# A change to a kernel

A Trainium2 kernel in Tile. Each change is traced through the code before it is run; then its result is given, and at the end why.

## The inputs

From the reference program:

~~~python
D_MODEL = 1024
BATCH = 1
SEQ = 512
DEPTH = 1
DEC_BATCH = 1
DEC_SEQ = 1024
PAST_LEN = 128
GRID_W = 64
HEAD_DIM = 64
RMS_EPS = 1e-6
NEG_INF = -1e30
NA_HEADS = 8
NA_WIN_ROWS = 8
NA_WIN_COLS = 16
NA_COL_BLOCK = 16
NA_KEY_COLS = NA_COL_BLOCK + NA_WIN_COLS
DIFF_HEADS = 4
DIFF_Q_BLOCK = 128
DIL_PAIRS = ((128, 1), (512, 4), (2048, 16))
DIL_GROUPS = 3
DIL_HEADS = 4
DIL_Q_BLOCK = 64
A_W = NA_HEADS * HEAD_DIM
B_QK = DIFF_HEADS * 2 * HEAD_DIM
B_W = DIFF_HEADS * 2 * HEAD_DIM
C_QKV = DIL_GROUPS * DIL_HEADS * HEAD_DIM
C_W = DIL_HEADS * HEAD_DIM
N_BRANCH = 3
IN_SPLITS = (A_W, A_W, A_W, A_W, B_QK, B_QK, B_W, B_W, C_QKV, C_QKV, C_QKV, C_W, N_BRANCH * D_MODEL)
IN_WIDTH = 4 * A_W + 2 * B_QK + 2 * B_W + 3 * C_QKV + C_W + N_BRANCH * D_MODEL
kernel_name = 'hybrid_natten_diff_dilated_encoder'
_drawn_inputs = setup_inputs
def setup_inputs(seed: int = 0) -> dict:
    key = jax.random.key(seed)
    ks = jax.random.split(key, 13)
    f32 = jnp.float32
    nrm = lambda k_, shape: jax.random.normal(k_, shape, dtype=f32)
    return {
        'x_prompt': nrm(ks[0], (BATCH, SEQ, D_MODEL)),
        'x_sample': nrm(ks[1], (DEC_BATCH, DEC_SEQ, D_MODEL)),
        'g_norm': 1.0 + 0.05 * nrm(ks[2], (DEPTH, D_MODEL)),
        'w_in': nrm(ks[3], (DEPTH, D_MODEL, IN_WIDTH)) * D_MODEL ** -0.5,
        'b_gate': 0.1 * nrm(ks[4], (DEPTH, N_BRANCH, D_MODEL)),
        'rpb': 0.1 * nrm(ks[5], (DEPTH, NA_HEADS, 2 * NA_WIN_ROWS - 1, 2 * NA_WIN_COLS - 1)),
        'lam_qk': 0.1 * nrm(ks[6], (DEPTH, 4, HEAD_DIM)),
        'g_diff': 1.0 + 0.05 * nrm(ks[7], (DEPTH, 2 * HEAD_DIM)),
        'w_br_a': nrm(ks[8], (DEPTH, A_W, D_MODEL)) * A_W ** -0.5,
        'w_br_b': nrm(ks[9], (DEPTH, B_W, D_MODEL)) * B_W ** -0.5,
        'w_br_c': nrm(ks[10], (DEPTH, C_W, D_MODEL)) * C_W ** -0.5,
        'w_out': nrm(ks[11], (DEPTH, D_MODEL, D_MODEL)) * D_MODEL ** -0.5,
        'g_final': 1.0 + 0.05 * nrm(ks[12], (D_MODEL,)),
    }
def setup_inputs(seed=0):
    import zlib
    import numpy as np
    out = dict(_drawn_inputs(seed))
    spreads = {}
    factors = {'b_gate': 5.637, 'rpb': 8.0, 'g_diff': 4.317}
    for name, (base, spread) in spreads.items():
        noise = np.random.default_rng([zlib.crc32(name.encode()), seed]).standard_normal(out[name].shape)
        drawn = base * np.exp(spread * noise) if base else spread * noise
        out[name] = __import__('jax').numpy.asarray(drawn.astype(out[name].dtype))
    for name, factor in factors.items():
        out[name] = (out[name] * factor).astype(out[name].dtype)
    return out
~~~

## The kernel

This version passes the check below. Parts that the changes do not touch are left out, as marked.

~~~python
from contextlib import ExitStack
import numpy as np
import concourse.bass as bass
import concourse.tile as tile
from concourse import mybir
F32 = mybir.dt.float32
F32R = mybir.dt.float32r
BF16 = mybir.dt.bfloat16
AF = mybir.ActivationFunctionType
OP = mybir.AluOpType
PSUM = bass.MemoryType.PSUM
DRAM = bass.MemoryType.DRAM
BIG = 1e30
EPS = 1e-6
D = 1024
INW = 9728
NTOK = 1536
QA, KA, VA, ZA = 0, 512, 1024, 1536
QB, KB, VB, ZB = 2048, 2560, 3072, 3584
QC, KC, VC, ZC, GL = 4096, 4864, 5632, 6400, 6656
SLOPE_B = [2.0 ** (-2 * (h + 1)) for h in range(4)]
KSTART = (0, 8, 24, 32)
# ... lines 23 to 27 left out
    def band(rel, ok, slope, dil):
        t = -slope * (dil * np.abs(rel)).astype(np.float32)
        return np.where(ok, t, np.float32(-BIG)).astype(np.float32) * np.float32(8)
# ... lines 31 to 53 left out
def rows(a, off, dims):
    return bass.AP(tensor=a.tensor, offset=a.offset + off, ap=[list(d) for d in dims])
class Buf:
    def __init__(self, prog, tag, shape, dtype, name):
        self.prog, self.tag, self.shape, self.dtype, self.name = prog, tag, list(shape), dtype, name
        self.free = int(np.prod(shape[1:]))
        self.seq = self.slot = self.real = None
        self.left = 0
        self.acc, self.last = [], []
class View:
    def __init__(self, buf, ap, chain=()):
        self.buf, self.ap, self.chain = buf, ap, chain
    def _next(self, ap, step):
        return View(self.buf, ap, self.chain + (step,))
    def __getitem__(self, idx):
        return self._next(self.ap[idx], lambda r: r[idx])
    def rearrange(self, pat, **kw):
        return self._next(self.ap.rearrange(pat, **kw), lambda r: r.rearrange(pat, **kw))
    def bitcast(self, dt):
        return self._next(self.ap, lambda r: r.bitcast(dt))
    def rows(self, off, dims):
        return self._next(rows(self.ap, off, dims), lambda r: rows(r[:], off, dims))
    def real(self):
        r = self.buf.real
        for f in self.chain:
            r = f(r)
        return r if self.chain else r[:]
    def size(self):
        n = 1
        for _, k in self.ap.ap[1:]:
            n *= k
        return n
    def box(self):
        off, dims = self.ap.offset, [list(d) for d in self.ap.ap]
        if self.buf.tag in ("dram",):
            return 0, 1, off, off + sum(s * (n - 1) for s, n in dims) + 1
        f = self.buf.free
        p0, f0 = off // f, off % f
        return p0, p0 + dims[0][1], f0, f0 + sum(s * (n - 1) for s, n in dims[1:]) + 1
def overlap(a, b):
    return a[0] < b[1] and b[0] < a[1] and a[2] < b[3] and b[2] < a[3]
def inside(a, b):
    return b[0] <= a[0] and a[1] <= b[1] and b[2] <= a[2] and a[3] <= b[3]
# ... lines 97 to 100 left out
    def __init__(self, prog, name, real):
        self.prog, self.name, self.real = prog, name, real
    def __getattr__(self, meth):
        def call(*args, **kw):
            self.prog.record(self, meth, args, kw)
        return call
class Program:
# ... lines 108 to 125 left out
    def template(self, shape, dtype):
        key = (tuple(shape), str(dtype))
        if key not in self.templates:
            self.templates[key] = self.scratch.dram_tensor(f"t{len(self.templates)}", list(shape), dtype,
                                                           kind="Internal").ap()
        return self.templates[key]
    def tile(self, tag, shape, dtype, name=None):
        b = Buf(self, tag, shape, dtype, name or tag)
        if tag in self.nseq:
            b.seq = self.nseq[tag]
            self.nseq[tag] += 1
        else:
            self.statics.append(b)
        return View(b, self.template(shape, dtype))
    def any(self, *ways):
        op = self.record(*ways[0])
        op.ways = [(e.name, m, ar, k, self.price(e.name, m, ar, k)) for e, m, ar, k in ways]
# ... lines 143 to 188 left out
    def operands(self, args, kw):
        outs = [kw["out"]] if "out" in kw else [args[0]]
        if kw.get("accum_out") is not None:
            outs.append(kw["accum_out"])
        ins = [x for x in list(args) + list(kw.values()) if isinstance(x, View) and all(x is not o for o in outs)]
        return outs, ins
    def price(self, eng, meth, args, kw):
# ... lines 196 to 212 left out
        if eng == "ACT":
            src = args[1].buf.tag in PSUM_TAGS
            return n * 0.000833 + (0.051 if src else 0.094) + 0.093 * (len(views) - 2), LAT, 0
        if eng == "DVE":
            psum = any(v.buf.tag in PSUM_TAGS for v in views)
# ... lines 218 to 227 left out
    def order(self):
# ... lines 229 to 240 left out
        def offer(o):
            if len(o.ways) == 1:
                load[o.eng] += o.cost
            for w in o.ways:
                heapq.heappush(ready[w[0]], (o.prio, o.idx, o))
# ... lines 246 to 250 left out
        def can(o):
# ... lines 252 to 257 left out
            for t, seqs in tags.items():
                if sorted(seqs) != list(range(nxt[t], nxt[t] + len(seqs))) or used[t] + len(seqs) > self.caps[t][1]:
                    return False
            for c, n in classes.items():
# ... lines 262 to 267 left out
        def way(o, e):
            return next(w for w in o.ways if w[0] == e)
        def better(o, e):
            mine = now + load[e] + way(o, e)[4][0]
            return any(w[0] != e and max(busy[w[0]], now) + load[w[0]] + w[4][0] < mine - eps for w in o.ways)
# ... lines 273 to 347 left out
    def emit(self, pools, static_pool, dram_pool):
        order = self.order()
        for b in self.statics:
            p = dram_pool if b.tag == "dram" else static_pool
            b.real = p.tile(b.shape, b.dtype, name=b.name, tag=f"{b.name}_{id(b)}")
        engs = {"SP": self.nc.sync, "ACT": self.nc.scalar, "DVE": self.nc.vector, "POOL": self.nc.gpsimd,
                "PE": self.nc.tensor}
        def val(x):
            return x.real() if isinstance(x, View) else x
        for o in order:
            for b in o.first:
# ... lines 359 to 361 left out
                b.real = pools[c][b.slot].tile(b.shape, b.dtype, tag=c, name=b.name)
            IDS.append((self.nc.next_id(), o))
            getattr(engs[o.eng], o.meth)(*[val(x) for x in o.args], **{k: val(x) for k, x in o.kw.items()})
LAT = 0.3
AHEAD = 600
SE = ["P"] * 4
LE = ["P", "D", "P", "D", "D", "D", "D"]
RESERVE = {"e": 2}
HS_AT = 25
DIRECT = 1
P_AT = list(range(12))
S_AT = [12 + 2 * i for i in range(12)]
SLOTS = {"k9": (2, 9216), "k8": (11, 8192), "k4": (15, 4096), "k2": (18, 2048), "k1": (3, 1024), "b": (8, 2048)}
CAPS = {"tab": ("k9", 2), "x": ("k9", 1), "wo9": ("k9", 1), "ybl": ("k9", 1), "tpl": ("k9", 1),
        "th": ("k8", 10), "v": ("k8", 1), "f": ("k8", 2), "fs": ("k8", 1), "p01": ("k8", 2), "yh": ("k8", 4), "wo8": ("k8", 3),
        "tp": ("k4", 7), "tl": ("k4", 4), "xp": ("k4", 4), "raw": ("k4", 3), "qk": ("k4", 7), "e": ("k4", 3),
        "stg": ("k4", 2), "vp": ("k4", 2), "gf": ("k4", 1), "pre": ("k4", 4), "yl": ("k8", 2), "ych": ("k4", 7),
        "wol": ("k4", 4), "mh": ("k4", 2), "ml": ("k4", 2), "mr": ("k4", 2), "xt": ("k4", 3),
        "tpb": ("k2", 6), "ws": ("k2", 3), "wh": ("k2", 3), "wl": ("k2", 3), "c": ("k2", 5),
        "pt": ("k2", 3), "ft": ("k2", 2), "y": ("k2", 2), "bb": ("k2", 2), "stp": ("k2", 2),
        "ycl": ("k2", 3), "yraw": ("k4", 4), "g": ("k2", 8), "mb": ("k2", 2), "wb": ("k1", 3)}
for _t, (_n, _w) in {"rstd": (2, 1), "ss": (2, 1), "ss2": (3, 2), "st": (4, 4), "cz": (4, 2), "stb": (4, 6),
                     "czb": (4, 4), "ssb": (4, 2), "st2": (2, 32), "s2n": (2, 32), "st1": (2, 32), "cmb": (1, 96),
                     "ff": (1, 32)}.items():
    SLOTS["s_" + _t] = (_n, 4 * _w)
    CAPS[_t] = ("s_" + _t, _n)
PSUM_TAGS = {"p": 2, "s": 3, "t": 2, "o": 1}
for _t, _n in PSUM_TAGS.items():
    CAPS[_t] = ("b", _n)
def build(ctx, tc, a):
    nc = tc.nc
    pg = Program(tc, nc, SLOTS, CAPS)
    act, dve, pool, pe = pg.act, pg.dve, pg.pool, pg.pe
    dma = pg.sync.dma_start
    def static(shape, name):
        return pg.tile("static", shape, F32, name)
    def load(dst, src, off, dims):
        dma(dst, src.rows(off, dims) if isinstance(src, View) else rows(src, off, dims))
    def pt_tile():
        return pg.tile("pt", [128, 512], F32)
    def small(n, tag):
        return pg.tile(tag, [128, n], F32)
    def copy(dst, src, scale=None, engines="AD"):
        ways = []
        if "A" in engines:
            ways.append((act, "activation", (dst, src, AF.Copy), {} if scale is None else {"scale": scale}))
        if "D" in engines and scale is None:
            ways.append((dve, "tensor_copy", (dst, src), {}))
        elif "D" in engines:
            ways.append((dve, "tensor_scalar", (dst, src, scale, None), {"op0": OP.mult}))
        pg.any(*ways)
    def tt(dst, x, y, op, engines="DP"):
        pg.any(*[({"D": dve, "P": pool}[e], "tensor_tensor", (dst, x, y), {"op": op}) for e in engines])
    def split(hi, lo, x, scale=None, psum=False, lo_on="DP"):
        copy(hi, x, scale)
        if scale is None:
            tt(lo, x, hi.bitcast(F32), OP.subtract, "D" if psum else lo_on)
        else:
            dve.scalar_tensor_tensor(lo, x, scale, hi.bitcast(F32), op0=OP.mult, op1=OP.subtract)
    ident = static([128, 128], "ident")
    dma(ident, a["c_ident"])
    mhalf = static([128, 4], "mhalf")
    pool.memset(mhalf, -0.5)
# ... lines 425 to 427 left out
    E = pg.tile("dram", [8, 48, 15, 32], F32, "E")
    YG = [pg.tile("dram", [10, 128, 512], F32, f"YG{i}") for i in range(3)]
    MG = [pg.tile("dram", [8, 128, 512], F32, f"MG{i}") for i in range(3)]
    def preamble():
        load(bg, a["b_gate"], 0, [[1, 128], [1024, 3], [128, 8]])
        load(gd, a["g_diff"], 0, [[1, 128], [1, 1]])
        lq = pg.tile("pre", [128, 4, 64], F32)
        load(lq, a["lam_qk"], 0, [[0, 128], [64, 4], [1, 64]])
        dve.tensor_scalar(bg, bg, 0.5, None, op0=OP.mult)
        dve.tensor_scalar(gd, gd, 0.8, None, op0=OP.mult)
        ls = static([128, 2], "ls")
        lt = pg.tile("pre", [128, 2, 64], F32)
        for i in range(2):
            dve.tensor_tensor_reduce(out=lt[:, i], in0=lq[:, 2 * i], in1=lq[:, 2 * i + 1], scale=1.0,
                                     scalar=0.0, op0=OP.mult, op1=OP.add, accum_out=ls[:, i:i + 1])
        act.activation(ls, ls, AF.Exp)
        dve.scalar_tensor_tensor(neglam, ls[:, 1:2], -0.2, ls[:, 0:1], op0=OP.add, op1=OP.subtract)
        fill = pg.tile("pre", [128, 480], F32)
        pool.memset(fill, -8 * BIG)
        for i in range(3):
            dma(E.rows(480 * i, [[1440, 128], [1, 480]]), fill, group="E")
        rp = pg.tile("pre", [120, 31], F32)
        load(rp, a["rpb"], 0, [[31, 120], [1, 31]])
        dve.tensor_scalar(rp, rp, 8.0, None, op0=OP.mult)
        R8 = pg.tile("dram", [8, 15, 31], F32, "R8")
        dma(R8.rows(0, [[31, 120], [1, 31]]), rp)
        def part(k):
            for ct, c in ((k // 4, 4 * (k % 4) + i) for i in range(4)):
                qc = (0, 16, 48)[ct] + c
                ks = (0, 8, 32)[ct]
                qs = min(max(qc - 8, 0), 48)
                dma(E[:, ct * 16 + c, :, qs - ks:qs - ks + 16],
                    R8[:, :, qs - qc + 15:qs - qc + 31], group="Ew")
        return part
    def rstd(ss):
        r = small(1, "rstd")
        pool.tensor_scalar(r, ss, 1.0 / D, EPS, op0=OP.mult, op1=OP.add)
        pool.tensor_tensor(r, r, mhalf[:, 0:1], op=OP.pow)
        return r
    xs = {"p": rows(a["x_prompt"], 0, [[D, 512], [1, D]]), "s": rows(a["x_sample"], 0, [[D, 1024], [1, D]])}
    def load_gf(src):
        g = pg.tile("gf", [128, D], F32)
        load(g, src, 0, [[0, 128], [1, D]])
        return g
    def hprep(s):
        x = xs[s]
        n = 256 if s == "p" else 512
        gf = load_gf(a["g_norm"])
        T = {}
        if n == 256:
            t12 = pg.tile("tpl", [128, 2, 4, n], F32R)
            lo = {"t1": t12[:, 0], "t2": t12[:, 1]}
        if n == 256:
            T["b01"] = pg.tile("p01", [128, 4, n], F32R), pg.tile("p01", [128, 4, n], BF16)
        for k in ("b00", "b10", "b11", "t2", "t3", "t1", "t4"):
            hi = pg.tile("tp" if n == 256 else "th", [128, 4, n], F32R)
            if k not in ("t1", "t2", "t3"):
                l = pg.tile("tpb" if n == 256 else "tl", [128, 4, n], BF16)
            elif n == 512:
                l = pg.tile("th", [128, 4, n], F32R)
            elif k == "t3":
                l = [pg.tile("tpb", [128, 2, n], F32R) for _ in range(2)]
            else:
                l = lo[k]
            T[k] = hi, l
        yield T
        for t in range(n // 128):
            f = pg.tile("f" if n == 256 else "fs", [128, 4, 4, 128], F32)
            if n == 256:
                x2 = [pg.tile("xp", [128, D], F32) for _ in range(2)]
            else:
                x2 = pg.tile("x", [128, 2, D], F32)
                x2 = [x2[:, 0], x2[:, 1]]
            for c in range(2):
                r0 = n * c + 128 * t
                xc = x2[c]
                dma(xc, x[r0:r0 + 128])
                sq = pg.tile("ft", [128, 512], F32)
                s2 = small(2, "ss2")
                act.activation(sq, xc[:, :512], AF.Square, accum_out=s2[:, 0:1])
                sq = pg.tile("ft", [128, 512], F32)
                dve.tensor_tensor_reduce(out=sq, in0=xc[:, 512:], in1=xc[:, 512:], scale=1.0, scalar=0.0,
                                         op0=OP.mult, op1=OP.add, accum_out=s2[:, 1:2])
                ss = small(1, "ss")
                dve.tensor_tensor(ss, s2[:, 0:1], s2[:, 1:2], op=OP.add)
                r = rstd(ss)
                dve.scalar_tensor_tensor(xc, xc, r, gf, op0=OP.mult, op1=OP.mult)
                for k in range(2):
                    transpose4(f[:, 2 * c + k].rearrange("p k t -> p (k t)"),
                               [xc[:, 512 * k + 128 * i:512 * k + 128 * i + 128] for i in range(4)])
            f00, f10, f01, f11 = (f[:, i] for i in range(4))
            def put(k, src):
                c = slice(128 * t, 128 * t + 128)
                hi, lo = T[k]
                if isinstance(lo, list):
                    for i in range(2):
                        split(hi[:, 2 * i:2 * i + 2, c], lo[i][:, :, c], src[:, 2 * i:2 * i + 2])
                else:
                    split(hi[:, :, c], lo[:, :, c], src)
            yield
            put("b00", f00)
            put("b10", f10)
            put("b11", f11)
            if n == 256:
                put("b01", f01)
            tt(f00, f01, f00, OP.subtract)
            tt(f01, f11, f01, OP.subtract)
            tt(f11, f11, f00, OP.subtract)
            yield
            put("t2", f11)
            put("t3", f01)
            put("t1", f00)
            tt(f10, f11, f10, OP.subtract)
            put("t4", f10)
            yield
    def split_w(raw, lo_on="DP", half=True):
        n = raw.ap.ap[1][1]
        wh = pg.tile("wh", [128, 4, 128], F32R)[:, :n]
        wl = pg.tile("wl", [128, 4, 128], F32R)[:, :n]
        split(wh, wl, raw, lo_on=lo_on)
        ws = [wh, wl, wh]
        if half:
            ws[2] = pg.tile("wb", [128, 4, 128], BF16)[:, :n]
            copy(ws[2], raw)
        return [[w[:, k] for k in range(n)] for w in ws]
    def mm3(ps, w, xh, xl):
        n = len(xh)
        for k in range(n):
            pe.matmul(ps, w[0][k], xh[k], start=k == 0, stop=False)
        for k in range(n):
            pe.matmul(ps, w[1][k], xh[k], start=False, stop=False)
        for k in range(n):
            pe.matmul(ps, w[2][k], xl[k], start=False, stop=k == n - 1)
    def strassen(col, T, n, put, direct):
        raw = []
        for k in range(2):
            r = pg.tile("raw", [128, 4, 256], F32)
            load(r, a["w_in"], col + 512 * k * INW, [[INW, 128], [128 * INW, 4], [1, 256]])
            raw.append(r)
        a0, a1 = (raw[k][:, :, :128] for k in range(2))
        b0, b1 = (raw[k][:, :, 128:] for k in range(2))
        if direct:
            for i, (w0, w1) in enumerate(((a0, a1), (b0, b1))):
                w = [x + y for x, y in zip(split_w(w0), split_w(w1))]
                c = pg.tile("c", [128, 512], F32)
                for j in range(2):
                    ps = pg.tile("p", [128, 512], F32)[:, :n]
                    mm3(ps, w, *[[T[f"b{k // 4}{j}"][x][:, k % 4] for k in range(8)] for x in range(2)])
                    copy(c[:, n * j:n * j + n], ps)
                put(i, 0, c)
            return
        def ws(x, y, op, on):
            s = pg.tile("ws", [128, 4, 128], F32)
            tt(s, x, y, op, on)
            return s
        def mul(x, q, on):
            hi, lo = T[q]
            w = split_w(x, on, q not in ("t1", "t2", "t3"))
            ps = pg.tile("p", [128, 512], F32)[:, :n]
            mm3(ps, w, [hi[:, k] for k in range(4)],
                [lo[k // 2][:, k % 2] if isinstance(lo, list) else lo[:, k] for k in range(4)])
            return ps
        ct, left = {}, [2, 2]
        def out(i, j):
            if n == 512:
                return pg.tile("c", [128, n], F32)
            if i not in ct:
                ct[i] = pg.tile("c", [128, 2, n], F32)
            return ct[i][:, j]
        def done(i, j, c):
            left[i] -= 1
            if n == 512:
                put(i, j, c)
            elif left[i] == 0:
                put(i, 0, ct[i].rearrange("p a b -> p (a b)"))
        s1 = ws(b0, b1, OP.add, SE[0])
        s2 = ws(s1, a0, OP.subtract, SE[1])
        c00 = out(0, 0)
        p = mul(a0, "b00", LE[0])
        copy(c00, p)
        s3 = ws(a0, b0, OP.subtract, SE[2])
        c01 = out(0, 1)
        p = mul(s2, "t2", LE[1])
        tt(c01, p, c00, OP.add, "D")
        s4 = ws(a1, s2, OP.subtract, SE[3])
        p = mul(a1, "b10", LE[2])
        tt(c00, p, c00, OP.add, "D")
        done(0, 0, c00)
        c10 = out(1, 0)
        p = mul(s3, "t3", LE[3])
        tt(c10, p, c01, OP.add, "D")
        c11 = out(1, 1)
        p = mul(s1, "t1", LE[4])
        tt(c11, p, c10, OP.add, "D")
        done(1, 1, c11)
        tt(c01, p, c01, OP.add, "D")
        p = mul(b1, "t4", LE[5])
        tt(c10, c10, p, OP.subtract, "D")
        done(1, 0, c10)
        p = mul(s4, "b11", LE[6])
        tt(c01, p, c01, OP.add, "D")
        done(0, 1, c01)
    U = {s: [pg.tile("dram", [nb, 128, 512], F32, f"U{s}{i}") for i in range(INW // 128)]
         for s, nb in (("p", 1), ("s", 2))}
    def project(s, col, T, direct=False):
        n = 256 if s == "p" else 512
        def put(i, j, c):
            if col >= GL:
                k = (col - GL) // 128 + i
                act.activation(c, c, AF.Tanh, scale=0.5, bias=bg[:, k // 8, k % 8:k % 8 + 1])
            dma(U[s][col // 128 + i][j], c)
        strassen(col, T, n, put, direct)
    def fetch(s, col, L):
        if L == 512:
            t = pg.tile("stp", [128, 512], F32)
            dma(t, U[s][col // 128][0])
        else:
            t = pg.tile("stg", [128, 1024], F32)
            dma(t.rearrange("p (b t) -> p b t", b=2), U[s][col // 128].rearrange("b p t -> p b t"))
        return t
    def nat(t, p0=0, p1=128):
        return t[p0:p1]
    def cls(t, p0=0, p1=128):
        return t[p0:p1].rearrange("p (c j m) -> p c j m", c=4, j=4)
    def src_view(x, view, p0=0, p1=128):
        return x[p0:p1].rearrange("p (m j c) -> p c j m", j=4, c=4) if view is cls else x[p0:p1]
    def pieces(x, view, L):
        if view != "blk":
            return [(lambda t, p0, p1: src_view(t, view, p0, p1), lambda t, p0, p1: view(t, p0, p1))]
        return [(lambda t, p0, p1, s=s: t[p0:p1, s:s + 512].rearrange("p (r b c) -> p b r c", b=4, c=16),
                 lambda t, p0, p1, s=s: t[p0:p1, s:s + 512].rearrange("p (b r c) -> p b r c", b=4, c=16))
                for s in range(0, L, 512)]
    def qk_tiles(n, L, dt=F32R):
        if L == 1024:
            return [pg.tile("qk", [128, 1024], dt) for _ in range(n)]
        out = []
        while len(out) < n:
            t = pg.tile("qk", [128, 2, 512], dt)
            out += [t[:, 0], t[:, 1]]
        return out[:n]
    def q_tiles(x, L, view, scale=None):
        q = qk_tiles(2, L)
        for f, g in pieces(x, view, L):
            for j in range(2):
                s, d = 64 * j, 64 - 64 * j
                split(g(q[j], s, s + 64), g(q[j], d, d + 64), f(x, s, s + 64), scale)
        return q
    def k_tiles(x, L, view):
        kh = qk_tiles(2, L)
        kl = qk_tiles(1, L)[0]
        for j in range(2):
            s, d = 64 * j, 64 - 64 * j
            for f, g in pieces(x, view, L):
                split(g(kh[j], s, s + 64), g(kl, s, s + 64), f(x, s, s + 64))
                copy(g(kh[j], d, d + 64), f(x, s, s + 64))
        return kh, kl
    def v_tile(L):
        return pg.tile("v", [128, 16, 128], F32) if L == 1024 else pg.tile("vp", [128, 8, 128], F32)
    def flat(v):
        return v.rearrange("p a c -> p (a c)")
    def transpose4(dst, srcs):
        ps = pg.tile("t", [128, 512], F32)
        for i, s in enumerate(srcs):
            pe.transpose(ps[:, 128 * i:128 * i + 128], s, ident)
        n = 128 * len(srcs)
        copy(dst, ps[:, :n])
    def z_tile(s, col, b):
        y = pg.tile("y", [128, 512], F32)
        dma(y, U[s][col // 128][b])
        t = pg.tile("ft", [128, 512], F32)
        act.activation(t, y, AF.Tanh, scale=0.5)
        dve.scalar_tensor_tensor(y, t, 1.0, y, op0=OP.add, op1=OP.mult)
        return y
    def e_tile():
        return pg.tile("e", [128, 1024], F32)
    def store_yg(s, b, chunk, y):
        dma(YG[b if s == "p" else 1 + b][chunk], y)
    def qk_scores(pss, q, kh, kl, qv, kv):
        for j in range(2):
            pe.matmul(pss[j], qv(q[j]), kv(kh[j]), start=True, stop=False)
        for j in range(2):
            s = slice(64 * j, 64 * j + 64)
            pe.matmul(pss[j], qv(q[j])[s], kv(kl)[s], start=False, stop=True)
    def transposed(es, n):
        if n <= 256:
            pt = pt_tile()
            transpose4(pt[:, :2 * n], [ej[:, 128 * i:128 * i + 128] for ej in es for i in range(n // 128)])
            return pt[:, :n], pt[:, n:2 * n]
        out = []
        for ej in es:
            out.append(pt_tile())
            transpose4(out[-1][:, :n], [ej[:, 128 * i:128 * i + 128] for i in range(n // 128)])
        return out
    def pv(dst, vs, pts):
        n = len(vs)
        for i in range(n):
            for j in range(2):
                s = slice(64 * j, 64 * j + 64)
                pe.matmul(dst[s], vs[i][:, s], pts[j][i], start=i == 0, stop=i == n - 1)
    def softmax_e(e, ps, bias, scale, st):
        dve.tensor_tensor_reduce(out=e, in0=ps, in1=bias, scale=scale, scalar=3e38,
                                 op0=OP.add, op1=OP.min, accum_out=st[:, 0:1])
        act.activation(e, e, AF.Exp, scale=-1.0, bias=st[:, 0:1], accum_out=st[:, 1:2])
    def mixer_a(sq, u, L):
        nh = L // 512
        nk = 12 if nh == 2 else 8
        n = nk * 32
        c0 = 128 * u
        tb = []
        for j in range(2):
            h = 2 * u + j
            t_ = pg.tile("tab", [128, 2304], F32)
            if nh == 2:
                pool.memset(t_, -8 * BIG)
            t = t_[:, :nh * 3 * nk * 32].rearrange("p (s c k) -> p s c k", s=nh, c=3)
            for s in range(nh):
                for r8 in range(8):
                    r = 8 * s + r8
                    rs = min(max(r - 4, 0), 8 * nh - 8)
                    k0 = rs - 4 * s
                    load(t[16 * r8:16 * r8 + 16, s, :, 32 * k0:32 * k0 + 256], E,
                         h * 48 * 480 + (rs - r + 7) * 32, [[480, 16], [16 * 480, 3], [1, 256]])
            tb.append(t)
        q = q_tiles(fetch(sq, QA + c0, L), L, "blk")
        kh, kl = k_tiles(fetch(sq, KA + c0, L), L, nat)
        v = v_tile(L)
        x = fetch(sq, VA + c0, L)
        for b in range(nh):
            sv = x[:, 512 * b:512 * b + 512].rearrange("p (r c) -> p r c", c=64)
            for g in range(2):
                vt = pg.tile("ft", [128, 512], F32)
                for cb in range(2 * g, 2 * g + 2):
                    copy(vt[:, 256 * (cb % 2):256 * (cb % 2) + 256].rearrange("p (r c) -> p r c", c=32),
                         sv[:, :, KSTART[cb]:KSTART[cb] + 32])
                transpose4(flat(v[:, 8 * b + 4 * g:8 * b + 4 * g + 4]),
                           [vt[:, 128 * i:128 * i + 128] for i in range(4)])
        for s in range(nh):
            o = pg.tile("o", [128, 512], F32)
            y = z_tile(sq, ZA + c0, s)
            for cb in range(4):
                ct = (0, 1, 1, 2)[cb]
                e = e_tile()
                st = small(4, "st")
                cz = small(2, "cz")
                pss = [pg.tile("s", [128, 512], F32)[:, :n] for _ in range(2)]
                qk_scores(pss, q, kh, kl, lambda t: t[:, 512 * s + 128 * cb:512 * s + 128 * cb + 128],
                          lambda t: t.rearrange("p (r c) -> p r c", c=64)[:, 4 * s:4 * s + nk, KSTART[cb]:KSTART[cb] + 32])
                es = [e[:, 512 * j:512 * j + n] for j in range(2)]
                for j in range(2):
                    softmax_e(es[j], pss[j], tb[j][:, s, ct], -0.125, st[:, 2 * j:2 * j + 2])
                    dve.reciprocal(cz[:, j:j + 1], st[:, 2 * j + 1:2 * j + 2])
                    dve.tensor_scalar(es[j], es[j], cz[:, j:j + 1], None, op0=OP.mult)
                pts = transposed(es, n)
                m = nk // 4
                pv(o[:, 128 * cb:128 * cb + 128],
                   [v[:, 8 * ((s + i) // 2) + 2 * cb + (s + i) % 2] for i in range(m)],
                   [[pt[:, 128 * i:128 * i + 128] for i in range(m)] for pt in pts])
            yv = y.rearrange("p (r b c) -> p b r c", b=4, c=16)
            dve.tensor_tensor(yv, o.rearrange("p (b r c) -> p b r c", b=4, c=16), yv, op=OP.mult)
            store_yg(sq, s, u, y)
    dist = {}
    def mixer_b(sq, u, L):
        nh = L // 512
        c0 = 128 * u
        if sq not in dist:
            dist[sq] = pg.tile("tab", [128, 2304], F32)[:, :1920]
            dma(dist[sq], a["c_dist"])
        q = q_tiles(fetch(sq, QB + c0, L), L, nat, 0.125 / SLOPE_B[u])
        kh, kl = k_tiles(fetch(sq, KB + c0, L), L, nat)
# ... lines 797 to 800 left out
        for i in range(L // 128):
# ... lines 802 to 804 left out
            elif i % 2:
                pair = pg.tile("tab", [128, 2, 1024], F32)
# ... lines 807 to 809 left out
            if i % 4 == 0:
                y = z_tile(sq, ZB + c0, i // 4)
            st = small(6, "stb")
            es = []
            for hf in range(nh):
                pss = [pg.tile("s", [128, 512], F32) for _ in range(2)]
# ... lines 816 to 818 left out
                for m in range(2):
                    dve.tensor_tensor_reduce(
                        out=pair[m][:, 512 * hf:512 * hf + 512], in0=pss[m], in1=dist[sq][:, x0:x0 + 512],
                        scale=-SLOPE_B[u], scalar=3e38 if hf == 0 else st[:, m:m + 1],
                        op0=OP.add, op1=OP.min, accum_out=st[:, 2 * hf + m:2 * hf + m + 1])
            for m in range(2):
                e = pair[m]
                nm = st[:, m:m + 1] if nh == 1 else st[:, 2 + m:3 + m]
                act.activation(e[:, :L], e[:, :L], AF.Exp, scale=-1.0, bias=nm, accum_out=st[:, 4 + m:5 + m])
                es.append(e)
            cz = small(4, "czb")
            dve.reciprocal(cz[:, 0:2], st[:, 4:6])
            dve.scalar_tensor_tensor(cz[:, 2:3], st[:, 4:5], cz[:, 1:2], neglam, op0=OP.mult, op1=OP.mult)
            w = es[0]
            dve.scalar_tensor_tensor(w[:, :L], es[1][:, :L], cz[:, 2:3], w[:, :L], op0=OP.mult, op1=OP.add)
            o = pg.tile("o", [128, 512], F32)
# ... lines 835 to 840 left out
            on = pt_tile()
            ss = small(2, "ssb")
            act.activation(on[:, :128], o[:, :128], AF.Copy)
            act.activation(on[:, 128:256], on[:, :128], AF.Square, scale=cz[:, 0:1], accum_out=ss[:, 0:1])
            pool.tensor_scalar(ss[:, 1:2], ss[:, 0:1], 1.0 / 128, EPS, op0=OP.mult, op1=OP.add)
            pool.tensor_tensor(ss[:, 1:2], ss[:, 1:2], mhalf[:, 0:1], op=OP.pow)
            pool.tensor_tensor(ss[:, 0:1], ss[:, 1:2], cz[:, 0:1], op=OP.mult)
            dve.tensor_scalar(on[:, :128], on[:, :128], ss[:, 0:1], None, op0=OP.mult)
            ot = pg.tile("t", [128, 512], F32)
            pe.transpose(ot[:, :128], on[:, :128], ident)
            c = 128 * (i % 4)
            dve.scalar_tensor_tensor(y[:, c:c + 128], ot[:, :128], gd, y[:, c:c + 128], op0=OP.mult, op1=OP.mult)
            if i % 4 == 3:
                store_yg(sq, i // 4, 4 + u, y)
    def dilated(sq, u, L):
        g1 = 128 * u + 256
        g2 = 128 * u + 512
        T = L // 128
        n4 = L // 4
        nch = n4 // 128
        t2 = pg.tile("tab", [128, 2304], F32)[:, :2 * (T // 4) * (n4 + 128)].rearrange("p (j s k) -> p j s k", j=2, s=T // 4)
        for j in range(2):
            dma(t2[:, j] if T == 8 else t2[:, j, 0], a["c_cs" if T == 8 else "c_cp"][2 * u + j])
        v = v_tile(L)
        for gi, g in enumerate((g1, g2)):
            x = fetch(sq, VC + g, L)
            vt = qk_tiles(1, L, F32)[0]
            copy(cls(vt), src_view(x, cls))
            for t4 in range(T // 4):
                transpose4(flat(v[:, T * gi + 4 * t4:T * gi + 4 * t4 + 4]),
                           [vt[:, 512 * t4 + 128 * i:512 * t4 + 128 * i + 128] for i in range(4)])
        q4 = q_tiles(fetch(sq, QC + g1, L), L, cls)
        kh, kl = k_tiles(fetch(sq, KC + g1, L), L, cls)
        qk16 = pg.tile("tab" if L == 1024 else "qk", [128, 2, L], F32)
# ... lines 875 to 877 left out
        O2 = qk_tiles(1, L, F32)[0]
        st = small(32, "st2")
        for t in range(T):
            c, hf = t // nch, t % nch
            if t % 4 == 0:
                o = pg.tile("o", [128, 512], F32)
            e = e_tile()
            pss = [pg.tile("s", [128, 512], F32) for _ in range(2)]
# ... lines 886 to 892 left out
            for j in range(2):
                k = 4 * t + 2 * j
                softmax_e(es[j], pss[j][:, :n], t2[:, j, hf], -0.125, st[:, k:k + 2])
            pts = transposed(es, n)
            pv(o[:, 128 * (t % 4):128 * (t % 4) + 128], [v[:, c * nch + i] for i in range(nch)] + [v[:, T + t]],
               [[pt[:, 128 * i:128 * i + 128] for i in range(nch + 1)] for pt in pts])
            if t % 4 == 3:
                m = L // 16
                nc_ = 512 // n4
                c0 = (t // 4) * nc_
                act.activation(O2[:, :L].rearrange("p (m j c) -> p c j m", j=4, c=4)[:, c0:c0 + nc_],
                               o.rearrange("p (c j m) -> p c j m", c=nc_, j=4), AF.Copy)
        S2 = pg.tile("dram", [1024, 4], F32, "S2")
        span = L // 16
        sv = st[:, :4 * T].rearrange("p (c h f) -> p c h f", c=4, f=4)
        for j in range(4):
            p0, hf = (span * j) % 128, (span * j) // 128
            dma(S2.rows(16 * j, [[64, span], [4, 4], [1, 4]]), sv[p0:p0 + span, :, hf], group="S2")
        s2n = small(32, "s2n")
        load(s2n[:, :4 * T].rearrange("p (t f) -> p t f", f=4), S2, 0, [[4, 128], [512, T], [1, 4]])
        return O2, s2n
    def mixer_c(sq, u, L, O2, s2n):
        T = L // 128
        c0 = 128 * u
        t1 = pg.tile("tab", [128, 2304], F32)[:, :512].rearrange("p (j k) -> p j k", j=2)
        for j in range(2):
            dma(t1[:, j], a["c_c1"][2 * u + j])
        v = v_tile(L)
        x = fetch(sq, VC + c0, L)
        ps = pg.tile("t", [128, 512], F32)
# ... lines 923 to 933 left out
        O1 = qk_tiles(1, L, F32)[0]
        s1 = small(32, "st1")
        for t in range(T):
            if t % 4 == 0:
                o = pg.tile("o", [128, 512], F32)
# ... lines 939 to 943 left out
            pss = [pg.tile("s", [128, 512], F32)[:, :n] for _ in range(2)]
            qk_scores(pss, q, kh, kl, lambda x: x[:, 128 * t:128 * t + 128], lambda x: x[:, k0:k1])
            es = [e[:, 512 * j:512 * j + n] for j in range(2)]
            for j in range(2):
                k = 4 * t + 2 * j
                softmax_e(es[j], pss[j], t1[:, j, x0:x0 + n], -0.125, s1[:, k:k + 2])
            nr = [cuts[i + 1] - cuts[i] for i in range(2)]
            if nr == [128, 128]:
                pts = transposed(es, n)
            else:
                pps = pg.tile("t", [128, 512], F32)
# ... lines 955 to 963 left out
            if t % 4 == 3:
                act.activation(O1[:, 512 * (t // 4):512 * (t // 4) + 512], o, AF.Copy)
        v1 = s1[:, :4 * T].rearrange("p (t j f) -> p f j t", j=2, f=2)
        v2 = s2n[:, :4 * T].rearrange("p (t j f) -> p f j t", j=2, f=2)
        w = small(96, "cmb")
        wv = w[:, :12 * T].rearrange("p (f j t) -> p f j t", f=6, j=2)
        dve.tensor_tensor(wv[:, 0], v1[:, 0], v2[:, 0], op=OP.min)
        dve.tensor_tensor(wv[:, 1], wv[:, 0], v1[:, 0], op=OP.subtract)
        dve.tensor_tensor(wv[:, 2], wv[:, 0], v2[:, 0], op=OP.subtract)
        act.activation(w[:, 2 * T:6 * T], w[:, 2 * T:6 * T], AF.Exp)
        dve.tensor_tensor(wv[:, 3], wv[:, 1], v1[:, 1], op=OP.mult)
        dve.tensor_tensor(wv[:, 4], wv[:, 2], v2[:, 1], op=OP.mult)
        dve.tensor_tensor(wv[:, 3], wv[:, 3], wv[:, 4], op=OP.add)
        dve.reciprocal(w[:, 8 * T:10 * T], w[:, 6 * T:8 * T])
        f = small(32, "ff")
        dve.tensor_tensor(f[:, :2 * T], w[:, 2 * T:4 * T], w[:, 8 * T:10 * T], op=OP.mult)
        dve.tensor_tensor(f[:, 2 * T:4 * T], w[:, 4 * T:6 * T], w[:, 8 * T:10 * T], op=OP.mult)
        ps = pg.tile("t", [128, 512], F32)
        pe.transpose(ps[:4 * T, :128], f[:, :4 * T], ident)
        fr = pt_tile()
        dve.tensor_copy(fr[:4 * T, :128], ps[:4 * T, :128])
        FD = pg.tile("dram", [32, 128], F32, "FD")
        dma(FD[:4 * T], fr[:4 * T, :128])
        for b in range(L // 512):
            y = z_tile(sq, ZC + c0, b)
            B = [pg.tile("bb", [128, 512], F32) for _ in range(2)]
            for g in range(2):
                for j in range(2):
                    load(B[g][64 * j:64 * j + 64], FD, (2 * g + j) * L + 512 * b, [[0, 64], [1, 512]])
            sl = slice(512 * b, 512 * b + 512)
            tt(B[0], B[0], O1[:, sl], OP.mult)
            tt(B[1], B[1], O2[:, sl], OP.mult)
            tt(B[0], B[0], B[1], OP.add)
            tt(y, B[0], y, OP.mult)
            store_yg(sq, b, 8 + u, y)
    def merge():
        yg = {}
        def load_y(t, br, his, los):
            k0, n = {"c": (8, 2), "b": (4, 4), "a": (0, 4)}[br]
            yg[t, br] = [], []
            for k in range(n):
                yg[t, br][0].append(his[k])
                yg[t, br][1].append(los[k])
                if k % 2 == 0:
                    r = pg.tile("yraw", [128, 2, 512], F32)
                    dma(r, YG[t][k0 + k:k0 + k + 2].rearrange("c p t -> p c t"))
                split(his[k], los[k], r[:, k % 2])
        def chunks(tag, n, dt):
            x = pg.tile(tag, [128, n, 512], dt)
            return [x[:, k] for k in range(n)]
        for t in range(3):
            load_y(t, "c", chunks("ych", 2, F32R), chunks("ycl", 2, BF16))
        lo = chunks("ybl", 8, BF16)
        for t in range(2):
            load_y(t, "b", chunks("ych", 2, F32R) + chunks("ych", 2, F32R), lo[4 * t:4 * t + 4])
        hi = chunks("yh", 4, F32R)
        lo2 = chunks("yl", 8, BF16)
        load_y(2, "b", hi, lo2[:4])
        hi = chunks("yh", 4, F32R)
        lo = chunks("yl", 8, BF16)
        load_y(0, "a", hi, lo[:4])
        load_y(1, "a", chunks("yh", 4, F32R), lo[4:])
        load_y(2, "a", chunks("yh", 4, F32R), lo2[4:])
        for d2 in range(4):
# ... lines 1028 to 1031 left out
            for br, n in (("c", 2), ("b", 4), ("a", 4)):
                raw[br] = pg.tile("raw", [128, 4, 256], F32)
                load(raw[br][:, :n], a["w_br_" + br], 256 * d2, [[D, 128], [128 * D, n], [1, 256]])
            for i in range(2):
                d = 2 * d2 + i
                acc, w = {}, {}
                def term(br, t):
# ... lines 1039 to 1042 left out
                    g = pg.tile("g", [128, 512], F32)
                    dma(g, U["p"][gate][0] if t == 0 else U["s"][gate][t - 1])
                    pb = pg.tile("s", [128, 512], F32)
                    mm3(pb, w[br], *yg[t, br])
                    dve.scalar_tensor_tensor(g, g, 1.0, pb, op0=OP.add, op1=OP.mult)
                    if t in acc:
                        tt(acc[t], acc[t], g, OP.add)
                    else:
                        acc[t] = g
                    if br == "a":
                        dma(MG[t][d], acc[t])
                if d < 7:
                    for br in "cba":
# ... lines 1056 to 1062 left out
    def prep_wo(n):
        for k in range(2):
            raw = pg.tile("mr", [128, 4, 256], F32), pg.tile("mr", [128, 4, 256], F32)
            hi = pg.tile("wo9" if n == k == 0 else "wo8", [128, 4, 512], F32R)
            lo = pg.tile("wol", [128, 4, 512], BF16)
            for i in range(2):
                load(raw[i], a["w_out"], 512 * n + 256 * i + 512 * k * D, [[D, 128], [128 * D, 4], [1, 256]])
                split(hi[:, :, 256 * i:256 * i + 256], lo[:, :, 256 * i:256 * i + 256], raw[i])
            wo[n, k] = hi, lo
    def out_load(t):
        r = pg.tile("mr", [128, 8, 128], F32)
        dma(r, MG[t // 4].rows(128 * (t % 4), [[512, 128], [128 * 512, 8], [1, 128]]))
        mh = pg.tile("mh", [128, 8, 128], F32R)
        ml = pg.tile("ml", [128, 8, 128], F32R)
        mb = pg.tile("mb", [128, 8, 128], BF16)
        split(mh, ml, r)
        copy(mb, mh.bitcast(F32))
        x = xs["p"][128 * t:128 * t + 128] if t < 4 else xs["s"][128 * (t - 4):128 * (t - 4) + 128]
        xt = pg.tile("xt", [128, D], F32)
        dma(xt, x)
        return (mh, ml, mb), xt, small(2, "ss2")
    def out_half(st, n):
        m, xt, s2 = st
        p_ = pg.tile("s", [128, 512], F32)
        i = 0
        for mx, wx in ((0, 0), (1, 0), (2, 1)):
            for k in range(8):
                pe.matmul(p_, m[mx][:, k], wo[n, k // 4][wx][:, k % 4], start=i == 0, stop=i == 23)
                i += 1
        xv = xt[:, 512 * n:512 * n + 512]
        dve.scalar_tensor_tensor(xv, p_, 0.25, xv, op0=OP.mult, op1=OP.add)
        sq = pg.tile("ft", [128, 512], F32)
        act.activation(sq, xv, AF.Square, accum_out=s2[:, n:n + 1])
    def out_end(t, st, gf):
        m, xt, s2 = st
        yo = a["y_p"][128 * t:128 * t + 128] if t < 4 else a["y_s"][128 * (t - 4):128 * (t - 4) + 128]
        ss = small(1, "ss")
        dve.tensor_tensor(ss, s2[:, 0:1], s2[:, 1:2], op=OP.add)
        r = rstd(ss)
        for n in range(2):
            v = slice(512 * n, 512 * n + 512)
            dve.scalar_tensor_tensor(xt[:, v], xt[:, v], r, gf[:, v], op0=OP.mult, op1=OP.mult)
        dma(yo, xt)
    def mark(x):
        MARKS.append((x, len(pg.ops)))
    cols = []
    for c in range(0, 512, 256):
        cols += [QB + c, KB + c, VB + c, ZB + c]
    cols += [QC + 256, KC + 256, QC + 512, KC + 512, VC + 256, VC + 512, QC, KC, VC, ZC]
    for c in range(0, 512, 256):
        cols += [QA + c, KA + c, VA + c, ZA + c]
    cols += list(range(GL, INW, 256))
    def mixers(sq, L):
        keep = {}
        units = [lambda u=u: mixer_b(sq, u, L) for u in range(4)]
        for u in range(2):
            units.append(lambda u=u: keep.__setitem__(u, dilated(sq, u, L)))
            units.append(lambda u=u: mixer_c(sq, u, L, *keep[u]))
        return units + [lambda u=u: mixer_a(sq, u, L) for u in range(4)]
    mark("hP")
    T, *_ = hprep("p")
    for i, c in enumerate(cols):
        mark(f"P {i}")
        project("p", c, T, i < DIRECT)
        if i == 2:
            part = preamble()
        elif 2 < i < 15:
            part(i - 3)
        if i >= HS_AT:
            mark("hS")
            if i == HS_AT:
                part = hprep("s")
                TS = next(part)
            next(part, None)
            if i == 37:
                list(part)
    mp, ms = mixers("p", 512), mixers("s", 1024)
    for i, c in enumerate(cols):
        mark(f"S {i}")
        project("s", c, TS)
        for j, k in enumerate(P_AT):
            if k == i:
                mark(f"aP {j}")
                mp[j]()
        for j, k in enumerate(S_AT):
            if k == i:
                mark(f"aS {j}")
                ms[j]()
    mark("merge")
    merge()
    mark("final")
    gf = load_gf(a["g_final"])
    sts = [out_load(0), out_load(1)]
    out_half(sts[0], 0)
    out_half(sts[1], 0)
    for t in range(12):
        if t > 1:
            sts.append(out_load(t))
            out_half(sts[t], 0)
        out_half(sts[t], 1)
        out_end(t, sts[t], gf)
    static_pool = ctx.enter_context(tc.tile_pool(name="static", bufs=1))
    dram_pool = ctx.enter_context(tc.tile_pool(name="dram", bufs=1, space=DRAM))
    pools = {}
    for c, (n, _) in SLOTS.items():
        kw = {"space": PSUM} if c == "b" else {}
        pools[c] = [ctx.enter_context(tc.tile_pool(name=f"{c}_{k}", bufs=1, **kw)) for k in range(n)]
    ctx.enter_context(tc.manual_schedule())
    pg.emit(pools, static_pool, dram_pool)
MARKS = []
IDS = []
_INS = ["x_prompt", "x_sample", "g_norm", "w_in", "b_gate", "rpb", "lam_qk", "g_diff",
        "w_br_a", "w_br_b", "w_br_c", "w_out", "g_final"]
def kernel(**inputs):
    import concourse.bacc as bacc
    from concourse.bass_utils import run_bass_kernel_spmd
    nc = bacc.Bacc("TRN2", target_bir_lowering=False, num_devices=1)
    arrays = {n: np.ascontiguousarray(inputs[n]) for n in _INS}
    arrays.update(host_constants())
    a = {n: nc.dram_tensor(n, x.shape, mybir.dt.from_np(x.dtype), kind="ExternalInput").ap()
         for n, x in arrays.items()}
    a["y_p"] = nc.dram_tensor("y_p", (512, D), F32, kind="ExternalOutput").ap()
    a["y_s"] = nc.dram_tensor("y_s", (1024, D), F32, kind="ExternalOutput").ap()
# ... lines 1186 to 1192 left out
~~~

## The check

Each version is built for the chip and then run in the instruction-level simulator with its race detector on. The run must end, and the outputs must be finite and agree with the reference within bounds. A version can fail by a data race, a semaphore race, a deadlock, NaN or inf, wrong values, a read of memory that it has not written, or a refusal by the build. The simulator fills memory that was never written with NaN and refuses most reads of bytes that still belong to an earlier tile. Tile gives a tile its slot at its first write; tiles of one tag take their slots in the order in which the code first writes them, while other ready work may be reordered; a deadlock over slots is found when the kernel is built.

## Change 1, to the kernel above

~~~diff
--- before.py
+++ after.py
@@ -490,56 +490,69 @@
             else:
                 l = lo[k]
             T[k] = hi, l
-        yield T
-        for t in range(n // 128):
-            f = pg.tile("f" if n == 256 else "fs", [128, 4, 4, 128], F32)
+        def put(k, src, t):
+            c = slice(128 * t, 128 * t + 128)
+            hi, lo = T[k]
+            if isinstance(lo, list):
+                for i in range(2):
+                    split(hi[:, 2 * i:2 * i + 2, c], lo[i][:, :, c], src[:, 2 * i:2 * i + 2])
+            else:
+                split(hi[:, :, c], lo[:, :, c], src)
+        def norm(t, c, f, xc):
+            r0 = n * c + 128 * t
+            dma(xc, x[r0:r0 + 128])
+            sq = pg.tile("ft", [128, 512], F32)
+            s2 = small(2, "ss2")
+            act.activation(sq, xc[:, :512], AF.Square, accum_out=s2[:, 0:1])
+            sq = pg.tile("ft", [128, 512], F32)
+            dve.tensor_tensor_reduce(out=sq, in0=xc[:, 512:], in1=xc[:, 512:], scale=1.0, scalar=0.0,
+                                     op0=OP.mult, op1=OP.add, accum_out=s2[:, 1:2])
+            ss = small(1, "ss")
+            dve.tensor_tensor(ss, s2[:, 0:1], s2[:, 1:2], op=OP.add)
+            r = rstd(ss)
+            dve.scalar_tensor_tensor(xc, xc, r, gf, op0=OP.mult, op1=OP.mult)
+            for k in range(2):
+                transpose4(f[:, 2 * c + k].rearrange("p k t -> p (k t)"),
+                           [xc[:, 512 * k + 128 * i:512 * k + 128 * i + 128] for i in range(4)])
+        def firsts(t, f):
+            put("b00", f[:, 0], t)
+            put("b10", f[:, 1], t)
+        def seconds(t, f):
             if n == 256:
-                x2 = [pg.tile("xp", [128, D], F32) for _ in range(2)]
-            else:
-                x2 = pg.tile("x", [128, 2, D], F32)
-                x2 = [x2[:, 0], x2[:, 1]]
-            for c in range(2):
-                r0 = n * c + 128 * t
-                xc = x2[c]
-                dma(xc, x[r0:r0 + 128])
-                sq = pg.tile("ft", [128, 512], F32)
-                s2 = small(2, "ss2")
-                act.activation(sq, xc[:, :512], AF.Square, accum_out=s2[:, 0:1])
-                sq = pg.tile("ft", [128, 512], F32)
-                dve.tensor_tensor_reduce(out=sq, in0=xc[:, 512:], in1=xc[:, 512:], scale=1.0, scalar=0.0,
-                                         op0=OP.mult, op1=OP.add, accum_out=s2[:, 1:2])
-                ss = small(1, "ss")
-                dve.tensor_tensor(ss, s2[:, 0:1], s2[:, 1:2], op=OP.add)
-                r = rstd(ss)
-                dve.scalar_tensor_tensor(xc, xc, r, gf, op0=OP.mult, op1=OP.mult)
-                for k in range(2):
-                    transpose4(f[:, 2 * c + k].rearrange("p k t -> p (k t)"),
-                               [xc[:, 512 * k + 128 * i:512 * k + 128 * i + 128] for i in range(4)])
+                put("b01", f[:, 2], t)
+            put("b11", f[:, 3], t)
+        def sums(t, f):
             f00, f10, f01, f11 = (f[:, i] for i in range(4))
-            def put(k, src):
-                c = slice(128 * t, 128 * t + 128)
-                hi, lo = T[k]
-                if isinstance(lo, list):
-                    for i in range(2):
-                        split(hi[:, 2 * i:2 * i + 2, c], lo[i][:, :, c], src[:, 2 * i:2 * i + 2])
-                else:
-                    split(hi[:, :, c], lo[:, :, c], src)
-            yield
-            put("b00", f00)
-            put("b10", f10)
-            put("b11", f11)
-            if n == 256:
-                put("b01", f01)
             tt(f00, f01, f00, OP.subtract)
             tt(f01, f11, f01, OP.subtract)
             tt(f11, f11, f00, OP.subtract)
+            put("t2", f11, t)
+            put("t3", f01, t)
             yield
-            put("t2", f11)
-            put("t3", f01)
-            put("t1", f00)
+            put("t1", f00, t)
             tt(f10, f11, f10, OP.subtract)
-            put("t4", f10)
+            put("t4", f10, t)
             yield
+        if n == 256:
+            fs = [pg.tile("f", [128, 4, 4, 128], F32) for _ in range(2)]
+            for c in range(2):
+                for t in range(2):
+                    norm(t, c, fs[t], pg.tile("xp", [128, D], F32))
+                    (seconds if c else firsts)(t, fs[t])
+            yield T
+            for t in range(2):
+                yield from sums(t, fs[t])
+            return
+        yield T
+        for t in range(4):
+            f = pg.tile("fs", [128, 4, 4, 128], F32)
+            x2 = pg.tile("x", [128, 2, D], F32)
+            for c in range(2):
+                norm(t, c, f, x2[:, c])
+            yield
+            firsts(t, f)
+            seconds(t, f)
+            yield from sums(t, f)
     def split_w(raw, lo_on="DP", half=True):
         n = raw.ap.ap[1][1]
         wh = pg.tile("wh", [128, 4, 128], F32R)[:, :n]
@@ -1120,10 +1133,13 @@
             units.append(lambda u=u: mixer_c(sq, u, L, *keep[u]))
         return units + [lambda u=u: mixer_a(sq, u, L) for u in range(4)]
     mark("hP")
-    T, *_ = hprep("p")
+    part = hprep("p")
+    T = next(part)
     for i, c in enumerate(cols):
         mark(f"P {i}")
         project("p", c, T, i < DIRECT)
+        if i == 0:
+            list(part)
         if i == 2:
             part = preamble()
         elif 2 < i < 15:
~~~

### Trace

1. Hunks in order.
 - `hprep` gains helpers `put(k, src, t)`, `norm`, `firsts`, `seconds` and the generator `sums`. They touch tags `ft`, `ss2`, `ss`, `rstd`, PSUM tag `t`, and the T tiles.
 - The prompt path (n = 256) allocates both `f` tiles at once, takes `xp` tiles one by one, runs c outside t, and yields T after the b-tiles are filled.
 - The sample path (n = 512) keeps one `fs` and one `x` per t. One yield moves from before the `t2` put to after the `t3` put.
 - The driver changes `T, *_ = hprep("p")` to `next(part)`, with `list(part)` after P 0.

2. Token rows. `r0 = n * c + 128 * t` for the prompt runs (c,t) = (0,0) row 0, (0,1) row 128, (1,0) row 256, (1,1) row 384. The destination is `f[:, 2 * c + k]` of `fs[t]`: c=0 fills indices 0 and 1, c=1 fills 2 and 3. `firsts` reads 0 and 1 after c=0; `seconds` reads 2 (b01) and 3 (b11) after c=1. Each index is written by its `transpose4` before the read. Columns `slice(128 * t, 128 * t + 128)` cover 0..255 over t = 0, 1.

3. Does P 0 read only b-tiles? `DIRECT = 1`, so `project("p", c, T, i < DIRECT)` at i=0 enters the `if direct` branch and reads `T[f"b{k // 4}{j}"]`: b00 and b10 for j=0, b01 and b11 for j=1, both hi and lo, columns 0..255. All four are recorded full before `yield T`. The branch returns before any t-key is used.

4. P 1 is the first Strassen product and reads t2, t3, t1, t4. `if i == 0: list(part)` runs after `project` at i=0, so both `sums(0, ...)` and `sums(1, ...)` are recorded before P 1. `part` is rebound by `preamble()` only at i=2, when the prompt generator is exhausted, and `part(i - 3)` starts at i=3.

5. Are the in-place differences still safe? `tt(f00, f01, f00, OP.subtract)` overwrites index 0, after `put("b00")` read it. The next lines overwrite f01 after b01's put, f11 after b11's put, and f10 after b10's put. The values stay: f00 = x01-x00, f01 = x11-x01, f11 = x11-f00, and f10 = f11-f10 for t4. t1 is put from f00 after the yield, and nothing changes f00 between. t2 and t3 are put before f10 changes, and neither uses f10. The arithmetic is the same.

6. Tag order. `pg.tile` gives `b.seq` at the call, and `can` demands `sorted(seqs) == list(range(nxt[t], ...))`. Would first writes leave creation order?
 - `tp` creation: b00, b10, b11, t2, t3, t1, t4. First writes recorded: b00, b10 (t=0, c=0), b11 (t=0, c=1), then t2, t3, t1, t4.
 - `tpb` creation: b00, b10, b11, two halves of t3, t4: six, cap 6. First writes follow that order.
 - `p01`: hi, then lo, as `split` writes them.
 - `tpl`: one tile, first written by t2's lo.
 - `f`: fs[0] by `norm(0, 0)`, fs[1] by `norm(1, 0)`. `xp`: four tiles, each written by its DMA directly after creation.
 Sequences agree throughout.

7. Sample order for `th`: b00, b10, b11, then t2 hi/lo, t3 hi/lo, t1 hi/lo, t4: ten of cap 10. New puts run b00, b10, b11 (the b01 put is under `if n == 256`), t2, t3, t1, t4. `tl` gets b00, b10, b11, t4. `x` and `fs`, cap 1 each, have all uses of trip t recorded before the tiles of trip t+1 are made.

8. Yield counts for the sample. After T, each t gives one yield after the norms, one inside `sums`, one at its end: three, twelve over four trips. The driver calls `next(part, None)` at i = 25..37, thirteen times, and i=37 adds `list(part)`. `cols` has 8+10+8+12 = 38 entries, so i=37 is the last. TS is complete before the S projections.

9. Can the new interleaving deadlock over shared slots? Class `k4` has 15: gf 1, tp 7, xp 4, raw 3 total exactly 15, and `pre` may compete with 4. An `xp` tile is freed after its transposes, which need `f` (both within cap 2), `ft`, `gf`, small tiles and PSUM `t`; none waits for tp or raw. The prep chain from lq to lt and the fill and rp DMAs do not wait for T either. Raw 3 + tp 7 + gf 1 = 11 leaves four slots for transient tiles, and lq plus lt need two.

10. Class `k8` has 11: f 2 and p01 2 make 4. Both `f` tiles now live across P 0, but P 0 asks for nothing in `k8`, and `sums` needs no further `k8` tile. Class `k9` has 2: tpl takes one, first written in `sums`; `tab` and `x` come much later.

11. Class `k2` has 18: tpb 6, ws 3, wh 3, wl 3 make 15, leaving three. P 0 may hold wh and wl while the b-tiles are pending; those need ft slots that free at once. A prompt Strassen call needs two `c` tiles, one per i: 17. The remaining slot serves `ft` in turn, and the norm chain holds one `ft` only as a discard. No circular hold forms. Lines of `order`, `can` and `record` are partly left out, so the dispatch heuristic itself is not settled here.

12. Operands. `x2[:, c]` is a [128, 1024] View, and `norm` slices it as before. Views stay on the same engines and dtypes; PSUM is read only by `copy` in `transpose4`, on ACT or DVE. The Trainium skill's PSUM page bars GpSimd from PSUM, and the `"DP"` subtractions here read only SBUF `f` tiles. Slot sizes: `f` is 4·4·128·4 = 8192 bytes, the `k8` width; `xp` is 4096, the `k4` width.

13. Closures: `put` gets t as an argument, so no late binding. `gf`, `x`, `n` and `T` are fixed in the generator. For the prompt, `return` ends the generator before the sample loop.

14. Weighing. No fault was found in data, order or count. The riskiest new access is P 1's read of `T["t2"]` now that T is handed out unfinished; `if i == 0: list(part)` closes it. What remains is a slot cycle from unseen scheduling lines, for which the class sums give no circle. The forecast is that the version passes.

Verdict before the run: it passes the check (chance of passing: 88 in 100).

### Result

The version passed the check.

## Why change 1 passed

A near version read memory that it had not written, or went out of bounds:

~~~text
RuntimeError: Attempt to read data for sbuf tensor tp_553 (id: 23) accessed memory that's uninitialized
~~~

From that version to this one:

~~~diff
--- before.py
+++ after.py
@@ -491,5 +491,4 @@
                 l = lo[k]
             T[k] = hi, l
-        yield T
         def put(k, src, t):
             c = slice(128 * t, 128 * t + 128)
~~~

The change gives the prompt tiles to the projections before all are filled, so it could most easily break at the first read. `T = next(part)` stops the generator at its first yield. `project("p", c, T, i < DIRECT)` with i = 0 takes the direct branch and reads `T[f"b{k // 4}{j}"]`, that is b00, b10, b01 and b11.

In this version the first yield on the prompt path stands after the loops over c and t, when `firsts` and `seconds` have recorded the writes of all four, columns 0 to 255. `list(part)` after i = 0 then records t2, t3, t1 and t4 before P 1, the first Strassen product.

The near version has one more `yield T`, directly after the tiles are created. There `next(part)` returned before any `norm` or `put`, so the matmuls of P 0 were recorded with no writer ahead of them. The message names `tp_553` as uninitialized. The tag is that of a hi tile; likely it is b00, the first that `mm3` reads, though the message names no instruction. The deciding rule comes from the code and the message: a read must be recorded after the writes that fill it. Recording order, set by the yields, is what the removed line upset.

On a chip. No chip run of this version is shown, and a pass in the simulator leaves that open.

The trace in hindsight. Step 3 decided it: it lists the four b-tiles that P 0 reads and places their filling before `yield T`. Step 4 closes the t-tiles with `list(part)`. Step 14 ranks P 1's read of t2 first, but the near version failed with P 0's reads unprotected, which step 3 had covered.

Step 11 is false in "the norm chain holds one `ft` only as a discard": `norm` creates two `sq` tiles, both of tag `ft`, whose cap is 2. Neither is read afterwards. Step 12 is false in saying that the `"DP"` subtractions read only `f` tiles: the one in `split` also reads `hi.bitcast(F32)`, a T tile, though that is in SBUF too. The other counts (15 in `k4`, ten `th`, twelve inner yields, 38 columns) hold.

Steps 9 to 11 lean on left-out scheduling lines; the pass settles that the build finds no slot deadlock here.

To carry over. When a generator that fills tiles is consumed by `next` instead of drained, find its first yield and list which tiles the very next consumer reads; every write of those must be recorded before that consumer reads them.
